# A change to a kernel

A Trainium2 kernel in Tile. Each change is traced through the code before it is run; then its result is given, and at the end why.

## The reference

~~~python
import math
import jax, jax.numpy as jnp
from jax import lax
import numpy as np
D_MODEL = 1024
BATCH = 1
SEQ = 2048
DEPTH = 1
MEM_LEN = 256
ATT_WIDTH = D_MODEL // 2
HEAD_DIM = 64
N_ATT_HEADS = ATT_WIDTH // HEAD_DIM
CONV_WIDTH = D_MODEL - ATT_WIDTH
CONV_K = 3
DILATED_PATTERNS = ((128, 1), (512, 4), (2048, 16))
N_MEM_HEADS = 4
MEM_HEAD_DIM = D_MODEL // N_MEM_HEADS
D_FF = 4 * D_MODEL
NORM_EPS = 1e-6
NEG_INF = -1e30
IN_COLS = 3 * ATT_WIDTH + 3 * CONV_WIDTH
kernel_name = "hybrid_dilated_attn_shortconv_block"
def rms_norm(x, g):
    xf = x.astype(jnp.float32)
    y = xf * lax.rsqrt(jnp.mean(xf * xf, axis=-1, keepdims=True) + NORM_EPS)
    return (y * g.astype(jnp.float32)).astype(x.dtype)
def dilated_window_attention(q, k, v, window, dilation):
    b, s, h, e = q.shape
    steps = window // dilation
    span = steps * dilation
    s_pad = -(-s // span) * span
    nb = s_pad // span
    pad = ((0, 0), (0, s_pad - s), (0, 0), (0, 0))
    def blocks(t):
        return jnp.pad(t, pad).reshape(b, nb, steps, dilation, h, e)
    def with_prev(t):
        prev = jnp.pad(t, ((0, 0), (1, 0), (0, 0), (0, 0), (0, 0), (0, 0)))[:, :-1]
        return jnp.concatenate([prev, t], axis=2)
    qb = blocks(q)
    kk = with_prev(blocks(k))
    vv = with_prev(blocks(v))
    scale = 1.0 / math.sqrt(e)
    scores = jnp.einsum('bnqrhe,bnkrhe->bnrhqk', qb, kk).astype(jnp.float32) * scale
    i = jnp.arange(steps)[:, None]
    j = jnp.arange(2 * steps)[None, :]
    band = (j >= i) & (j <= i + steps)
    has_prev = (jnp.arange(nb) > 0)[:, None, None]
    valid = band[None] & (has_prev | (j[None] >= steps))
    scores = jnp.where(valid[None, :, None, None], scores, NEG_INF)
    lse = jax.nn.logsumexp(scores, axis=-1)
    p = jnp.exp(scores - lse[..., None]).astype(v.dtype)
    o = jnp.einsum('bnrhqk,bnkrhe->bnqrhe', p, vv)
    o = o.reshape(b, s_pad, h, e)[:, :s]
    lse = jnp.transpose(lse, (0, 1, 4, 2, 3)).reshape(b, s_pad, h)[:, :s]
    return o, lse
def short_gated_conv(bg, cg, xc, conv_w):
    u = cg * xc
    up = jnp.pad(u, ((0, 0), (CONV_K - 1, 0), (0, 0)))
    s = u.shape[1]
    conv = sum(up[:, tap:tap + s] * conv_w[tap] for tap in range(CONV_K))
    return bg * conv
def hybrid_mixer(h, w_in, conv_w, g_attn_out, g_conv_out, w_out):
    b, s, _ = h.shape
    proj = h @ w_in
    q, k, v, bg, cg, xc = jnp.split(proj, 6, axis=-1)
    q = q.reshape(b, s, N_ATT_HEADS, HEAD_DIM)
    k = k.reshape(b, s, N_ATT_HEADS, HEAD_DIM)
    v = v.reshape(b, s, N_ATT_HEADS, HEAD_DIM)
    outs, lses = [], []
    for window, dilation in DILATED_PATTERNS:
        o, lse = dilated_window_attention(q, k, v, window, dilation)
        outs.append(o)
        lses.append(lse)
    mix_w = jax.nn.softmax(jnp.stack(lses, axis=0), axis=0)
    attn = jnp.einsum('pbsh,pbshe->bshe', mix_w, jnp.stack(outs, axis=0).astype(jnp.float32))
    attn = attn.astype(h.dtype).reshape(b, s, ATT_WIDTH)
    conv = short_gated_conv(bg, cg, xc, conv_w)
    merged = jnp.concatenate([rms_norm(attn, g_attn_out), rms_norm(conv, g_conv_out)], axis=-1)
    return merged @ w_out
def memory_cross_attention(h, mem_n, w_q_mem, w_kv_mem, w_o_mem):
    b, s, _ = h.shape
    q = (h @ w_q_mem).reshape(b, s, N_MEM_HEADS, MEM_HEAD_DIM)
    kv = mem_n @ w_kv_mem
    k, v = jnp.split(kv, 2, axis=-1)
    k = k.reshape(b, MEM_LEN, N_MEM_HEADS, MEM_HEAD_DIM)
    v = v.reshape(b, MEM_LEN, N_MEM_HEADS, MEM_HEAD_DIM)
    scores = jnp.einsum('bshe,bmhe->bhsm', q, k).astype(jnp.float32) / math.sqrt(MEM_HEAD_DIM)
    p = jax.nn.softmax(scores, axis=-1).astype(v.dtype)
    o = jnp.einsum('bhsm,bmhe->bshe', p, v).reshape(b, s, D_MODEL)
    return o @ w_o_mem
def squared_relu_mlp(h, w_up, w_down):
    a = jax.nn.relu(h @ w_up)
    return (a * a) @ w_down
def setup_inputs(seed: int = 0) -> dict:
    key = jax.random.key(seed)
    ks = jax.random.split(key, 17)
    f32 = jnp.float32
    def dense(k, fan_in, shape, gain=1.0):
        return jax.random.normal(k, shape, f32) * (gain * fan_in ** -0.5)
    def gain(k, n):
        return 1.0 + 0.02 * jax.random.normal(k, (n,), f32)
    return {
        "x": jax.random.normal(ks[0], (BATCH, SEQ, D_MODEL), f32),
        "mem": jax.random.normal(ks[1], (BATCH, MEM_LEN, D_MODEL), f32),
        "g_mix": gain(ks[2], D_MODEL),
        "w_in": dense(ks[3], D_MODEL, (D_MODEL, IN_COLS)),
        "conv_w": dense(ks[4], CONV_K, (CONV_K, CONV_WIDTH)),
        "g_attn_out": gain(ks[5], ATT_WIDTH),
        "g_conv_out": gain(ks[6], CONV_WIDTH),
        "w_out": dense(ks[7], D_MODEL, (D_MODEL, D_MODEL), 0.5),
        "g_xattn": gain(ks[8], D_MODEL),
        "g_mem": gain(ks[9], D_MODEL),
        "w_q_mem": dense(ks[10], D_MODEL, (D_MODEL, D_MODEL)),
        "w_kv_mem": dense(ks[11], D_MODEL, (D_MODEL, 2 * D_MODEL)),
        "w_o_mem": dense(ks[12], D_MODEL, (D_MODEL, D_MODEL), 0.5),
        "g_mlp": gain(ks[13], D_MODEL),
        "w_up": dense(ks[14], D_MODEL, (D_MODEL, D_FF)),
        "w_down": dense(ks[15], D_FF, (D_FF, D_MODEL), 0.5),
        "g_final": gain(ks[16], D_MODEL),
    }
def reference(x, mem, g_mix, w_in, conv_w, g_attn_out, g_conv_out, w_out,
              g_xattn, g_mem, w_q_mem, w_kv_mem, w_o_mem,
              g_mlp, w_up, w_down, g_final):
    for _ in range(DEPTH):
        x = x + hybrid_mixer(rms_norm(x, g_mix), w_in, conv_w, g_attn_out, g_conv_out, w_out)
        x = x + memory_cross_attention(rms_norm(x, g_xattn), rms_norm(mem, g_mem),
                                       w_q_mem, w_kv_mem, w_o_mem)
        x = x + squared_relu_mlp(rms_norm(x, g_mlp), w_up, w_down)
    return rms_norm(x, g_final)
_drawn_inputs = setup_inputs
def setup_inputs(seed=0):
    import zlib
    import numpy as np
    out = dict(_drawn_inputs(seed))
    spreads = {}
    factors = {'g_mix': 3.424,
     'g_attn_out': 8.0,
     'g_conv_out': 8.0,
     'g_xattn': 8.0,
     'g_mem': 8.0,
     'g_mlp': 4.941,
     'g_final': 2.866}
    for name, (base, spread) in spreads.items():
        noise = np.random.default_rng([zlib.crc32(name.encode()), seed]).standard_normal(out[name].shape)
        drawn = base * np.exp(spread * noise) if base else spread * noise
        out[name] = __import__('jax').numpy.asarray(drawn.astype(out[name].dtype))
    for name, factor in factors.items():
        out[name] = (out[name] * factor).astype(out[name].dtype)
    return out
~~~

## The kernel

This version passes the check below. Parts that the changes do not touch are left out, as marked.

~~~python
import concourse.bass as bass
from concourse import mybir
F32 = mybir.dt.float32
F32R = mybir.dt.float32r
AF = mybir.ActivationFunctionType
OP = mybir.AluOpType
AX = mybir.AxisListType
PSUM = bass.MemoryType.PSUM
T, D, FF, J = 2048, 1024, 4096, 256
KC = D // 128
NTB = T // 512
HT = 1024
EPS = 1e-6
NEG = -1e30
QIX = {(pat, l): 2 * pat + l for pat in range(3) for l in range(2)}
NPAGE, NW, NS = 20, 6, 9
def f(ap):
    return ap.bitcast(F32)
class Later:
    def __init__(self):
        self.t, self.n, self.todo = 0, 0, []
    def at(self, d, fn, *args):
        self.todo.append((self.t + d, self.n, fn, args))
        self.n += 1
    def tick(self):
        self.t += 1
        due = sorted(x for x in self.todo if x[0] <= self.t)
        self.todo = [x for x in self.todo if x[0] > self.t]
        for _, _, fn, args in due:
            fn(*args)
    def flush(self):
        while self.todo:
            self.tick()
def body(tc, a, out):
    with tc.manual_schedule():
        _body(tc, a, out)
def _body(tc, a, out):
    nc = tc.nc
    pe, dve, act, pool, sp = nc.tensor, nc.vector, nc.scalar, nc.gpsimd, nc.sync
    cp = tc.alloc_tile_pool(name="const", bufs=1)
    dp = tc.alloc_tile_pool(name="dram", bufs=1, space=bass.MemoryType.DRAM)
    mp = tc.alloc_tile_pool(name="main", bufs=1)
    pp = tc.alloc_tile_pool(name="psum", bufs=1, space=PSUM)
    lt = Later()
    later, tick = lt.at, lt.tick
    def page(shape, dt=F32):
        return mp.tile(shape, dt, name="pg", tag="pg", bufs=NPAGE)
    def w4(shape, dt=F32):
        return mp.tile(shape, dt, name="w4", tag="w4", bufs=NW)
    def s2(shape, dt=F32):
        return mp.tile(shape, dt, name="s2", tag="s2", bufs=NS)
    def bank(shape=(128, 512)):
        return pp.tile(list(shape), F32, name="ps", tag="ps", bufs=8)
    def const(name, shape):
        t = cp.tile(shape, F32, name=name)
        sp.dma_start(t, a[name])
        return t
    vd = dp.tile([3, T, 512], F32, name="vd")
    qkd = dp.tile([4, 8, 128, T], F32, name="qkd")
    cvd = dp.tile([4, 128, T], F32, name="cvd")
    atd = dp.tile([4, 128, T], F32, name="atd")
    x1d = dp.tile([KC, 128, T], F32, name="x1d")
    x2d = dp.tile([KC, 128, T], F32, name="x2d")
    kvd = dp.tile([2, 2, 128, KC, J], F32, name="kvd")
    mzd = dp.tile([4, 2, 3, 2, T], F32, name="mzd")
    btd = dp.tile([4, 3, 2, T], F32, name="btd")
    def split(hi, lo, src, eng=None):
        act.activation(hi, src, AF.Copy)
        (eng or dve).tensor_tensor(lo, src, f(hi), OP.subtract)
    def mm3(ps, items):
        n = len(items)
        for i, (wh, wl, xh, xl) in enumerate(items):
            pe.matmul(ps, wh, xh, start=i == 0, stop=False)
            pe.matmul(ps, wh, xl, start=False, stop=False)
            pe.matmul(ps, wl, xh, start=False, stop=i == n - 1)
    def rsqrt(dst, src, n, width):
        tmp = cp.tile([128, 32], F32, name="tmp", bufs=2)
        ms, s, r, t = (tmp[:, i * n:(i + 1) * n] for i in range(4))
        dve.tensor_scalar(ms, src, 1.0 / width, EPS, OP.mult, OP.add)
        act.activation(s, ms, AF.Sqrt)
        dve.reciprocal(r, s)
        dve.tensor_tensor(t, r, r, OP.mult)
        dve.tensor_tensor(t, t, ms, OP.mult)
        dve.tensor_scalar(t, t, -0.5, 1.5, OP.mult, OP.add)
        dve.tensor_tensor(dst, r, t, OP.mult)
    def rows(acc):
        st = bank()
        n = acc.shape[1] // 128
        for j in range(n):
            pe.matmul(st[:, j:j + 1], acc[:, j * 128:j * 128 + 128], ones, start=True, stop=True)
        return st[:, :n]
    def bcast(r):
        rb = bank()
        n = r.shape[1]
        for j in range(n):
            pe.transpose(rb[:, j * 128:j * 128 + 128], r[:, j:j + 1].to_broadcast([128, 128]), ident)
        return rb[:, :n * 128]
    def rvec():
        return cp.tile([128, 8], F32, name="rvec", bufs=4)
    def addsq(acc, c, eng=None):
        if acc is None:
            acc = s2([128, c.shape[1]])
            act.activation(acc, c, AF.Square)
            return acc
        sq = s2([128, c.shape[1]])
        act.activation(sq, c, AF.Square)
        (eng or pool).tensor_tensor(acc, acc, sq, OP.add)
        return acc
    class Weights:
        def __init__(self, srcs, eng, pair=False, deep=False):
            self.srcs, self.eng, self.pair, self.deep, self.raw, self.hl = srcs, eng, pair, deep, {}, {}
        def load(self, i):
            if i >= len(self.srcs) or i in self.raw:
                return
            if self.pair:
                i -= i % 2
                t = page([128, 2, KC, 128])
                for j in range(2):
                    self.raw[i + j] = t[:, j]
                    sp.dma_start(t[:, j], self.srcs[i + j].rearrange("p (k c) -> p k c", k=KC))
            else:
                self.raw[i] = w4([128, KC, 128])
                sp.dma_start(self.raw[i], self.srcs[i].rearrange("p (k c) -> p k c", k=KC))
        def split(self, i):
            if i < len(self.srcs) and i not in self.hl:
                self.load(i)
                self.hl[i] = w4([128, KC, 128], F32R), w4([128, KC, 128], F32R)
                split(*self.hl[i], self.raw[i], self.eng)
        def get(self, i):
            self.split(i)
            self.load(i + 1)
            self.split(i + 1)
            self.load(i + 2)
            self.load(i + 3)
            if self.pair:
                self.load(i + 4)
            if self.deep:
                self.split(i + 2)
            return self.hl[i]
    xt = {}
    def ld_x(n, pieces=2):
        if n < 8 and n not in xt:
            if n < 2:
                t_ = page([128, KC, 256])
                xt[n] = [t_[:, :4], t_[:, 4:]]
            else:
                xt[n] = [w4([128, 4, 256]) for _ in range(2)]
            if n:
                for i in range(2):
                    sp.dma_start(xt[n][i], a["xT"][:, 4 * i:4 * i + 4, n * 256:n * 256 + 256])
    ld_x(0)
    wvr = [page([128, 4, 512]) for i in range(2)]
    g_mix = cp.tile([128, KC], F32, name="g_mix")
# ... lines 154 to 159 left out
    ones = cp.tile([128, 1], F32, name="ones")
    dve.memset(ones, 1.0)
    dummy = cp.tile([128, 1], F32, name="dummy")
# ... lines 163 to 174 left out
    r1 = cp.tile([128, 16], F32, name="r1")
    r1s = cp.tile([128, 16], F32, name="r1s")
    ss2 = cp.tile([128, 16], F32, name="ss2")
    rc = cp.tile([128, 16], F32, name="rc")
    wv = [[page([128, 4, 512], F32R) for l in range(2)] for i in range(2)]
    H = {}
    rx, rbx, accx = {}, {}, {}
    def xk(n, k):
        return xt[n][k // 4][:, k % 4]
    def stat_sq(n, i):
        if n < 8:
            sq = s2([128, 2, 256])
            act.activation(sq, xt[n][i // 2][:, 2 * (i % 2):2 * (i % 2) + 2], AF.Square)
            accx[n, i] = sq
    def stat_add(n, i):
        if n < 8:
            if i < 3:
                dve.tensor_tensor(accx[n, 0], accx[n, 0], accx[n, i + 1], OP.add)
            else:
                accx[n] = accx[n, 0][:, 0]
                dve.tensor_tensor(accx[n], accx[n], accx[n, 0][:, 1], OP.add)
    def stat_sum(n):
        for i in range(4):
            stat_sq(n, i)
            if i:
                stat_add(n, i - 1)
        stat_add(n, 3)
    def stat_mm(n):
        if n < 8:
            st = rows(accx[n])
            rx[n] = cp.tile([128, 2], F32, name="rx", bufs=4)
            rsqrt(rx[n], st, 2, D)
    def stat_rb(n):
        if n < 8:
            rbx[n] = bcast(rx[n])
    def hslice(k, t0, n, l):
        return H[t0 // 512, k // 4, l][:, k % 4, t0 % 512:t0 % 512 + n]
    def scale_k(n, k):
        if n < 8:
            t0 = n * 256
            for l in range(2):
                if (t0 // 512, k // 4, l) not in H:
                    H[t0 // 512, k // 4, l] = page([128, 4, 512], F32R)
            dve.scalar_tensor_tensor(xk(n, k), xk(n, k), g_mix[:, k:k + 1], rbx[n], op0=OP.mult, op1=OP.mult)
    def split_k(n, k):
        if n < 8:
            split(hslice(k, n * 256, 256, 0), hslice(k, n * 256, 256, 1), xk(n, k), pool)
    def norm_all(n, k0=0, k1=KC):
        for k in range(k0, k1):
            scale_k(n, k)
            split_k(n, k)
    def store_v(b, vs):
        a_, rr = divmod(b, 4)
        sp.dma_start(vd[2, b * 128:b * 128 + 128, :], vs)
        sp.dma_start(vd[1].rearrange("(n rr a u) c -> rr a n u c", n=4, rr=4, a=4)[rr, a_], vs)
        sp.dma_start(vd[0].rearrange("(n r u) c -> r n u c", n=16, r=16)[b], vs)
    def v_block(b, fn=None, *args):
        ps = bank()
        for k in range(KC):
            xh, xl = (hslice(k, b * 128, 128, l) for l in range(2))
            wh, wl = (wv[k // 4][l][:, k % 4] for l in range(2))
            for j, (st_, mv) in enumerate(((xh, wh), (xh, wl), (xl, wh))):
                pe.matmul(ps, st_, mv, start=k == 0 and j == 0, stop=k == KC - 1 and j == 2)
            if fn and k == 3:
                fn(*args)
        return ps
    def v_out(b, ps, scale=1.0):
        vs = s2([128, 512])
        act.activation(vs, ps, AF.Copy, scale=scale)
        later(1, store_v, b, vs)
    def v_outs(n, pss):
        for j in range(2):
            v_out(2 * n + j, pss[j], rx[n][:, j:j + 1])
    XU = {}
    def raw_split(n, k):
        if k == 0:
            XU[n] = [page([128, KC, 256], F32R) for l in range(2)]
        hi, lo = (XU[n][l][:, k] for l in range(2))
        g = g_mix[:, k:k + 1]
        act.activation(hi, xk(n, k), AF.Copy, scale=g)
        dve.scalar_tensor_tensor(lo, xk(n, k), g, f(hi), op0=OP.mult, op1=OP.subtract)
    def raw_v(n, k, pss):
        wh, wl = (wv[k // 4][l][:, k % 4] for l in range(2))
        for j in range(2):
            xh, xl = (XU[n][l][:, k, j * 128:j * 128 + 128] for l in range(2))
            for i, (st_, mv) in enumerate(((xh, wh), (xh, wl), (xl, wh))):
                pe.matmul(pss[j], st_, mv, start=k == 0 and i == 0, stop=k == KC - 1 and i == 2)
    WS = Weights([a["w_in"][i] for i in range(20)], pool)
    pss = [bank(), bank()], [bank(), bank()]
# ... lines 264 to 289 left out
    ps = v_block(4, stat_mm, 3)
# ... lines 291 to 295 left out
    ps = v_block(5, stat_mm, 4)
# ... lines 297 to 312 left out
        ps = v_block(2 * n)
# ... lines 314 to 316 left out
        ps = v_block(2 * n + 1, stat_mm, n + 2)
# ... lines 318 to 335 left out
    def proj(m):
        w = WS.get(m)
        for tb in range(NTB):
            ps = bank()
            mm3(ps, [(w[0][:, k], w[1][:, k], hslice(k, tb * 512, 512, 0), hslice(k, tb * 512, 512, 1))
                     for k in range(KC)])
            yield tb, slice(tb * 512, tb * 512 + 512), ps
            tick()
    def dma(dst, src):
        sp.dma_start(dst, src)
    mem = {}
    def mem_load():
        mem["x"] = page([128, KC, J])
        sp.dma_start(mem["x"], a["memT"])
    def mk(k):
        return mem["x"][:, k]
    def mem_sum():
        acc = None
        for k in range(KC):
            acc = addsq(acc, mk(k), dve)
        mem["acc"] = acc
    def mem_rows():
        st = rows(mem["acc"])
        mem["r"] = rvec()
        rsqrt(mem["r"][:, :2], st, 2, D)
    def mem_scale():
        rb = bcast(mem["r"][:, :2])
        mem["hl"] = [page([128, KC, J], F32R) for l in range(2)]
        for k in range(KC):
            dve.scalar_tensor_tensor(mk(k), mk(k), g_mem[:, k:k + 1], rb, op0=OP.mult, op1=OP.mult)
            split(mem["hl"][0][:, k], mem["hl"][1][:, k], mk(k), pool)
    for pr in range(4):
        for i in range(2):
# ... lines 369 to 373 left out
            if i == 0:
                Q = {(pat, l): page([128, T], F32R) for pat in (0, 1) for l in (0, 1)}
# ... lines 376 to 389 left out
    def conv_rows(tb):
        rsqrt(rc[:, tb * 4:tb * 4 + 4], rows(cacc[tb]), 4, 512)
# ... lines 392 to 394 left out
        for tb, ts, ps in proj(8 + 3 * c):
# ... lines 396 to 399 left out
        for tb, ts, ps in proj(9 + 3 * c):
# ... lines 401 to 408 left out
        for tb, ts, ps in proj(10 + 3 * c):
# ... lines 410 to 418 left out
    K, QT, VT = {}, {}, {}
    def load_q(pr, pat):
        for h in range(2):
            QT[pr, pat, h] = t_ = page([128, T], F32R)
            for l in range(2):
                sp.dma_start(f(t_[l * 64:l * 64 + 64]), qkd[pr, QIX[pat, l], h * 64:h * 64 + 64])
    def load_k(pr, h, i):
        K[pr, h, i] = t_ = page([128, T], F32R)
        src = qkd[pr, 6 + i, h * 64:h * 64 + 64]
        sp.dma_start(f(t_[0:64]), src)
        if pr:
            sp.dma_start(f(t_[64:128]), src)
    def dup_k(h, i):
        dve.tensor_copy(K[0, h, i][64:128], f(K[0, h, i][0:64]))
    def load_v(pr, pat):
        VT[pr, pat] = t_ = page([128, 16, 128])
        sp.dma_start(t_, vd[pat].rearrange("(b q) c -> q b c", q=128)[:, :, pr * 128:pr * 128 + 128])
# ... lines 436 to 440 left out
    def halves(t_, pat):
        if pat == 1:
            return t_.rearrange("p (a h u) -> p h a u", a=4, h=2)
        return t_.rearrange("p (r h u) -> p h r u", r=16, h=2)
    def first(pat, b):
        return pat == 2 or (pat == 1 and b < 4) or (pat == 0 and b == 0)
    def qk(i):
        pr, pat, b = units[i]
        if pat == 2 and b == 0:
            stat[pr] = cp.tile([128, 3, 96], F32, name="stat", bufs=2)
# ... lines 451 to 461 left out
        S = bank()
        Sm = s2([128, 512])
        P = s2([128, 512])
# ... lines 465 to 506 left out
    def kblocks(i):
        pr, pat, b = units[i]
        if first(pat, b):
            return [(0, b)]
        return [(0, b - 4 if pat == 1 else b - 1), (1, b)]
    def tr(i):
        kbs = kblocks(i)
        pt = bank()
        t_ = s2([128, 2, 2, 128])
        for j, (half, _) in enumerate(kbs):
            for h in range(2):
                pe.transpose(pt[:, j * 256 + h * 128:j * 256 + h * 128 + 128],
                             PR[i][:, h * 256 + half * 128:h * 256 + half * 128 + 128], ident)
        w = 256 * len(kbs)
        dve.tensor_copy(t_.rearrange("p i h q -> p (i h q)")[:, :w], pt[:, :w])
        PTT[i] = t_
    def pv(i):
# ... lines 524 to 530 left out
        V = VT[pr, pat]
# ... lines 532 to 547 left out
    def comb_t(pr):
        cb["s"] = ts_ = w4([128, 2, 128])
        for i in range(2):
            tp = bank()[:96, :128]
            pe.transpose(tp, stat[pr][:, 2 * i], ident)
            dve.tensor_copy(ts_[:96, i], tp)
    def comb_st(pr):
        ts_ = cb["s"]
        for i in range(2):
            d = mzd[pr, i]
            for h in range(2):
                sp.dma_start(d[0, h].rearrange("(r b u) -> b r u", r=16, b=16), ts_[h * 16:h * 16 + 16, i])
                sp.dma_start(d[1, h].rearrange("(a b u) -> b a u", a=4, b=16), ts_[32 + h * 16:48 + h * 16, i])
            sp.dma_start(d[2].rearrange("h (b q) -> (h b) q", b=16), ts_[64:96, i])
    def comb_ld(pr):
        cb["w"] = w4([128, 14, 32])
        for i in range(2):
            sp.dma_start(cb["w"][:, i * 3:i * 3 + 3],
                         mzd[pr, i].rearrange("p h t -> p (h t)").rearrange("p (g c) -> g p c", c=32))
    def comb_w(pr, part, eng):
        w = cb["w"]
        M, e, ez = w[:, 12], w[:, 6:9], w[:, 9:12]
# ... lines 570 to 583 left out
    def comb_bt(pr):
        sp.dma_start(btd[pr].rearrange("p h t -> p (h t)").rearrange("p (g c) -> g p c", c=32), cb["w"][:, 6:9])
    def comb_tb(pr, tb, eng, bts):
        ts = slice(tb * 512, tb * 512 + 512)
        N = [NT[pr, i] for i in range(3)]
        for i in range(3):
            eng.tensor_tensor(N[i][:, ts], N[i][:, ts], bts[i], OP.mult)
            if i:
                eng.tensor_tensor(N[0][:, ts], N[0][:, ts], N[i][:, ts], OP.add)
    def comb_ldb(pr, tb, eng, d1, d2):
        ts = slice(tb * 512, tb * 512 + 512)
        b01 = w4([128, 2, 512])
        b2 = w4([128, 2, 512])
        bts = [b01[:, 0], b01[:, 1], b2[:, 0]]
        for h in range(2):
            hs = slice(h * 64, h * 64 + 64)
            sp.dma_start(b01[hs], btd[pr, 0:2, h, ts].unsqueeze(0).to_broadcast([64, 2, 512]))
            sp.dma_start(b2[hs, 0], btd[pr, 2, h:h + 1, ts].to_broadcast([64, 512]))
        later(d1, comb_tb, pr, tb, eng, bts)
        if pr < 3:
            later(d2, dma, atd[pr, :, ts], NT[pr, 0][:, ts])
    def combine(pr):
        last = pr == 3
        eng = dve if last else pool
        for d, fn in zip((1, 1, 4) if last else (1, 2, 4), (comb_t, comb_st, comb_ld)):
# ... lines 609 to 617 left out
    WO = {}
    wraw = {}
    def wo_load(half, j):
        t_ = w4([128, 2, 4, 128])
        for i in range(2):
            wraw[half, 2 * j + i] = t_[:, i]
            sp.dma_start(t_[:, i], a["w_out"][2 * j + i].rearrange("p (k c) -> p k c", k=KC)[:, 4 * half:4 * half + 4])
    def wo_split(half, m, eng=None):
        if m not in WO:
            WO[m] = page([128, 2, KC, 128], F32R)
        ks = slice(4 * half, 4 * half + 4)
        split(WO[m][:, 0, ks], WO[m][:, 1, ks], wraw[half, m], eng)
    yb = {}
    def y_load(i, tb):
        yb[i, tb] = d = {"y": page([128, 4, 512])}
        n = (3, 4)[i]
        sp.dma_start(d["y"][:, :n], (atd, cvd)[i][:n, :, tb * 512:tb * 512 + 512].rearrange("k p t -> p k t"))
        d["k"] = [d["y"][:, k] for k in range(n)]
        if i == 0:
            d["k"].append(NT[3, 0][:, tb * 512:tb * 512 + 512])
        else:
            d["r"] = rc[:, tb * 4:tb * 4 + 4]
    def y_sum(i, tb):
        d = yb[i, tb]
        acc = None
        for k in range(4):
            acc = addsq(acc, d["k"][k], dve)
        d["acc"] = acc
    def y_rows(i, tb):
        d = yb[i, tb]
        st = rows(d["acc"])
        d["r"] = rvec()[:, :4]
        rsqrt(d["r"], st, 4, 512)
    def y_rb(i, tb):
        d = yb[i, tb]
        d["rb"] = bcast(d["r"])
        d["hl"] = [page([128, 4, 512], F32R) for l in range(2)]
    def y_k(i, tb, k, eng):
        d = yb[i, tb]
        y = d["k"][k]
        dve.scalar_tensor_tensor(y, y, g_ac[:, 4 * i + k:4 * i + k + 1], d["rb"], op0=OP.mult, op1=OP.mult)
        split(d["hl"][0][:, k], d["hl"][1][:, k], y, eng)
    def y_scale(i, tb, t0, step=0, eng=pool):
        later(t0, y_rb, i, tb)
        for k in range(4):
            later(t0 + step * (k + 1), y_k, i, tb, k, eng)
    X1 = {}
    def x1_load(tb):
        X1[tb] = [page([128, 4, 512]) for _ in range(2)]
        for i in range(2):
            sp.dma_start(X1[tb][i], a["xT"][:, 4 * i:4 * i + 4, tb * 512:tb * 512 + 512])
    for i in range(2):
        KV = [page([128, KC, J], F32R) for l in range(2)]
# ... lines 671 to 711 left out
    def x1_rows(tb, acc):
        st = rows(acc)
        rsqrt(r1[:, tb * 4:tb * 4 + 4], st, 4, D)
        dve.tensor_scalar(r1s[:, tb * 4:tb * 4 + 4], r1[:, tb * 4:tb * 4 + 4], -1.0 / 16, None, OP.mult)
        dve.tensor_scalar(r1[:, tb * 4:tb * 4 + 4], r1[:, tb * 4:tb * 4 + 4], 1.0 / 16, None, OP.mult)
    KV = {}
    def kv_load(i):
        for l in range(2):
            KV[i, l] = page([128, KC, J], F32R)
            sp.dma_start(f(KV[i, l]), kvd[i, l])
    WS = Weights([a["w_qT"][i] for i in range(8)] + [a["w_o"][i] for i in range(8)], pool, True, True)
    def attn_prep(tb, t0):
        if tb:
            later(t0, y_load, 0, tb)
        later(t0 + 1, y_sum, 0, tb)
        later(t0 + 3, y_rows, 0, tb)
        y_scale(0, tb, t0 + 4)
# ... lines 729 to 775 left out
    A = [[page([128, 2, 1024], F32R) for i in range(4)] for l in range(2)]
    B = [[None] * 4, [None] * 4]
    for h in range(4):
        js = slice(h * J, h * J + J)
        bk = [bank() for i in range(4)]
        for e in range(2):
            wh, wl = WS.get(2 * h + e)
            kh, kl = KV[0, 0][:, 2 * h + e], KV[0, 1][:, 2 * h + e]
            for fc in range(KC):
                ps = bk[fc // 2][:, fc % 2 * J:fc % 2 * J + J]
                for j, (st_, mv) in enumerate(((wh, kh), (wh, kl), (wl, kh))):
                    pe.matmul(ps, st_[:, fc], mv, start=e == 0 and j == 0 and fc % 2 == 0, stop=e == 1 and j == 2,
                              skip_group_check=True)
                if e and fc % 2:
                    for l in range(2):
                        for i in range(2):
# ... lines 792 to 794 left out
                            if l == 0:
                                act.activation(ah, ps, AF.Copy, scale=g)
                            else:
                                dve.scalar_tensor_tensor(al, ps, g, f(ah), op0=OP.mult, op1=OP.subtract)
            tick()
    x1t = {}
    def x1s_load(c):
        if c == 0:
            x1t[c] = [s2([128, 4, 128]) for _ in range(2)]
            for i in range(2):
                sp.dma_start(x1t[c][i], x1d[4 * i:4 * i + 4, :, :128].rearrange("k p t -> p k t"))
        elif c < 16:
            x1t[c] = w4([128, KC, 128])
            sp.dma_start(x1t[c], x1d[:, :, c * 128:c * 128 + 128].rearrange("k p t -> p k t"))
    def x1s_split(c):
        if c == 0:
            raw = x1t[c]
            t_ = page([128, 2, KC, 128], F32R)
            x1t[c] = t_[:, 0], t_[:, 1]
            for i in range(2):
                split(t_[:, 0, 4 * i:4 * i + 4], t_[:, 1, 4 * i:4 * i + 4], raw[i], dve if i else pool)
        elif c < 16:
            raw = x1t[c]
            x1t[c] = w4([128, KC, 128], F32R), w4([128, KC, 128], F32R)
            split(*x1t[c], raw, pool)
    for h in range(4):
        for l in range(2):
            B[l][h] = page([128, 2, 1024], F32R)
        bk = [[bank() for nh in range(2)] for jb in range(2)]
        for e in range(2):
            if (h, e) == (3, 0):
                later(1, x1s_load, 0)
                later(2, x1s_split, 0)
            wh, wl = WS.get(8 + 2 * h + e)
            vh, vl = KV[1, 0][:, 2 * h + e], KV[1, 1][:, 2 * h + e]
            for jb in range(2):
                jl = slice(jb * 128, jb * 128 + 128)
                for nh in range(2):
                    ns = slice(nh * 4, nh * 4 + 4)
                    for j, (st_, mv) in enumerate(((vh, wh), (vh, wl), (vl, wh))):
                        pe.matmul(bk[jb][nh], st_[:, jl], mv[:, ns], start=e == 0 and j == 0, stop=e == 1 and j == 2)
                    if e:
                        cs = slice(nh * 512, nh * 512 + 512)
                        split(B[0][h][:, jb, cs], B[1][h][:, jb, cs], bk[jb][nh])
            tick()
    lt.flush()
    PB, PT5 = {}, {}
    x1s_load(1)
    def scores(c):
# ... lines 844 to 846 left out
        S = [bank(), bank()]
        sm = cp.tile([128, 16], F32, name="small", bufs=3)
        P = [s2([128, 2, J]) for _ in range(2)]
        for n in range(2):
            ns = slice(n * 512, n * 512 + 512)
            mm3(S[n], [(xh[:, k], xl[:, k], A[0][k // 2][:, k % 2, ns], A[1][k // 2][:, k % 2, ns]) for k in range(KC)])
            S4 = S[n].rearrange("p (h j) -> p h j", h=2)
            dve.tensor_reduce(sm[:, 2 * n:2 * n + 2], S4, op=OP.max, axis=AX.X)
            dve.tensor_scalar(sm[:, 4 + 2 * n:6 + 2 * n], sm[:, 2 * n:2 * n + 2], r1s[:, c:c + 1], None, OP.mult)
            for h in range(2):
                act.activation(P[n][:, h], S4[:, h], AF.Exp, bias=sm[:, 4 + 2 * n + h:5 + 2 * n + h], scale=r1[:, c:c + 1],
                               accum_out=sm[:, 8 + 2 * n + h:9 + 2 * n + h])
            dve.reciprocal(sm[:, 12 + 2 * n:14 + 2 * n], sm[:, 8 + 2 * n:10 + 2 * n])
            for h in range(2):
                dve.tensor_scalar(P[n][:, h], P[n][:, h], sm[:, 12 + 2 * n + h:13 + 2 * n + h], None, OP.mult)
        PT5[c] = P
    def trans(c):
        tb, b = divmod(c, 2)
        if b == 0:
            PB[tb] = [page([128, KC, 256], F32R) for l in range(2)]
        bs = slice(b * 128, b * 128 + 128)
        for n in range(2):
            pt = bank((128, 4, 128))
            Pf = PT5[c][n].rearrange("p h j -> p (h j)")
            for i in range(4):
                pe.transpose(pt[:, i], Pf[:, i * 128:i * 128 + 128], ident)
            split(PB[tb][0][:, n * 4:n * 4 + 4, bs], PB[tb][1][:, n * 4:n * 4 + 4, bs], pt)
    def x2_rows(tb, acc):
        st = rows(acc)
        dve.tensor_copy(ss2[:, tb * 2:tb * 2 + 2], st)
    def outp(tb):
        ts = slice(tb * 256, tb * 256 + 256)
        acc = None
        xs = {}
        def ld(m):
            if m < KC:
                xs[m] = s2([128, 2, 256])
                sp.dma_start(xs[m], x1d[m:m + 2, :, ts].rearrange("k p t -> p k t"))
        ld(0)
        for m in range(0, KC, 2):
            ld(m + 2)
            ps = bank()
            for i in range(2):
                mm3(ps[:, i * 256:i * 256 + 256],
                    [(B[0][k // 2][:, k % 2, (m + i) * 128:(m + i) * 128 + 128],
                      B[1][k // 2][:, k % 2, (m + i) * 128:(m + i) * 128 + 128], PB[tb][0][:, k], PB[tb][1][:, k])
                     for k in range(KC)])
            x = xs[m].rearrange("p k t -> p (k t)")
            dve.tensor_tensor(x, ps, x, OP.add)
            for i in range(2):
                acc = addsq(acc, xs[m][:, i])
            later(1, dma, x2d[m:m + 2, :, ts].rearrange("k p t -> p k t"), xs[m])
            tick()
        later(2, x2_rows, tb, acc)
    order = (1, 2, 6, 7, 4, 5, 3)
    X, C, Y, WQ, WP, OP_, S2_ = {}, {}, {}, {}, {}, {}, {}
    ssr, acc_ = {}, {}
    QUAD = [(0, 0), (0, 1), (1, 0), (1, 1)]
    LOOK = 3
    def half(hf, j):
        return slice(hf * HT + j * 512, hf * HT + j * 512 + 512)
    def x_load(hf, i, j):
        X[hf, i, j] = page([128, 4, 512])
        sp.dma_start(X[hf, i, j], x2d[4 * i:4 * i + 4, :, half(hf, j)].rearrange("k p t -> p k t"))
    def x_rs(hf, j):
        ssr[hf, j] = rvec()
        rsqrt(ssr[hf, j][:, :4], ss2[:, hf * 8 + j * 4:hf * 8 + j * 4 + 4], 4, D)
    def x_rb(hf, j):
        ssr["rb", hf, j] = bcast(ssr[hf, j][:, :4])
    def x_scale(hf, j, k):
        x = X[hf, k // 4, j][:, k % 4]
        dve.scalar_tensor_tensor(x, x, g_mlp[:, k:k + 1], ssr["rb", hf, j], op0=OP.mult, op1=OP.mult)
    def y_in(hf, i, j):
        Y[hf, i, j] = page([128, 4, 512])
        sp.dma_start(Y[hf, i, j], x2d[4 * i:4 * i + 4, :, half(hf, j)].rearrange("k p t -> p k t"))
    def w_load(s, i, j):
        if s < 16:
            WQ[s, i, j] = page([128, 4, 512])
            r = s // 2 % 4 * 8 + 4 * i
            sp.dma_start(WQ[s, i, j], a["w_down" if s % 2 else "w_up"][r:r + 4, :, j * 512:j * 512 + 512].rearrange("m p c -> p m c"))
    def w_prep(n):
        if n >= 16 * 28:
            return
        s, r = divmod(n, 28)
        p, m = order[r // 4], r % 4
        a11, a12, a21, a22 = (WQ[s, i, j][:, m] if (s, i, j) in WQ else None for i, j in QUAD)
        if p == 6:
            dve.tensor_tensor(a11, a11, a21, OP.subtract)
            S2_[m] = s2([128, 512])
            dve.tensor_tensor(S2_[m], a22, a11, OP.subtract)
        if p == 5:
            dve.tensor_tensor(a21, a21, a22, OP.add)
        if p == 3:
            dve.tensor_tensor(S2_[m], a12, S2_[m], OP.subtract)
        src = {1: a11, 2: a12, 6: S2_.get(m), 7: a11, 4: a22, 5: a21, 3: S2_.get(m)}[p]
        WP[n] = t_ = w4([128, 2, 4, 128], F32R)
        split(t_[:, 0].rearrange("p k c -> p (k c)"), t_[:, 1].rearrange("p k c -> p (k c)"), src, pool if m % 2 else dve)
    def o_prep(o, k):
        if o >= 16 * 7:
            return
        s, r = divmod(o, 7)
        p, hf = order[r], s // 8
        down = s % 2
        if k == 0:
            OP_[o] = OP_[o - 2] if p == 4 else [page([128, 4, 512], F32R) for l in range(2)]
        hi, lo = (OP_[o][l][:, k] for l in range(2))
        b11, b12, b21, b22 = (C[s - 1, i, j][:, k] if down else X[hf, i, j][:, k] for i, j in QUAD)
        t_ = None
        if p == 6 and down:
            dve.tensor_tensor(b12, b22, b12, OP.subtract)
            dve.tensor_tensor(b11, b11, b12, OP.add)
        elif p in (4, 5) or (p in (6, 7) and not down):
            t_ = s2([128, 512])
            if down:
                dve.tensor_tensor(t_, b21 if p == 4 else b22, b11, OP.subtract)
            elif p == 4:
                dve.tensor_tensor(t_, b21, f(hi), OP.subtract)
                dve.tensor_tensor(t_, t_, f(lo), OP.subtract)
            elif p == 5:
                dve.tensor_tensor(t_, b12, b11, OP.subtract)
            else:
                dve.tensor_tensor(t_, b22, b12, OP.subtract)
                if p == 6:
                    dve.tensor_tensor(t_, t_, b11, OP.add)
        src = {1: b11, 2: b21, 6: b11, 7: b12, 4: None, 5: None, 3: b22}[p] if t_ is None else t_
        split(hi, lo, src, pool if k % 2 else dve)
    DST = {1: (0, 0), 2: (0, 0), 6: (0, 1), 7: (1, 1), 4: (1, 0), 5: (1, 1), 3: (0, 1)}
    DONE = (2, 4, 5, 3)
    bk = {}
    def mlp_mm(n, cols=slice(0, 512), mid=None):
        s, r = divmod(n, 28)
        p, m = order[r // 4], r % 4
        if cols.start == 0:
            if p in (1, 2, 5):
                bk[p, m] = bank()
        ps = bk[{6: 1, 7: 1, 4: 1, 3: 5}.get(p, p), m][:, cols]
        wt, o = WP[n], OP_[n // 4]
        for k in range(4):
            for j, (l, x) in enumerate(((0, 0), (0, 1), (1, 0))):
                pe.matmul(ps, wt[:, l, k], o[x][:, k, cols], start=k == 0 and j == 0 and p in (1, 2, 5),
                          stop=k == 3 and j == 2, skip_group_check=True)
            if mid and k == 1:
                mid()
        return ps
    def up_out(n, ps):
        s, r = divmod(n, 28)
        p, m = order[r // 4], r % 4
        i, j = DST[p]
        if (s, i, j) not in C:
            C[s, i, j] = page([128, 4, 512])
        c = C[s, i, j][:, m]
        if p in (1, 6, 7):
            act.activation(c, ps, AF.Copy)
            return
        if p == 4:
            act.activation(c, ps, AF.Relu)
        else:
            dve.tensor_tensor(c, ps, c, OP.add)
            act.activation(c, c, AF.Relu)
        act.activation(c, c, AF.Square)
    def fin_rows(hf, j):
        st = rows(acc_[hf, j])
        ssr["f", hf, j] = rvec()
        rsqrt(ssr["f", hf, j][:, :4], st, 4, D)
    def fin_rb(hf, j):
        ssr["fb", hf, j] = bcast(ssr["f", hf, j][:, :4])
    def fin_m(hf, j, k):
        y = Y[hf, k // 4, j][:, k % 4]
        dve.scalar_tensor_tensor(y, y, g_fin[:, k:k + 1], ssr["fb", hf, j], op0=OP.mult, op1=OP.mult)
        if k % 4 == 3:
            sp.dma_start(out[k - 3:k + 1, :, half(hf, j)].rearrange("k p t -> p k t"), Y[hf, k // 4, j])
    def final(hf, j):
        later(1, fin_rows, hf, j)
        later(2, fin_rb, hf, j)
        for k in range(KC):
            later(3 + k // 2, fin_m, hf, j, k)
    def down_out(n, ps):
        s, r = divmod(n, 28)
        p, m, hf = order[r // 4], r % 4, s // 8
        i, j = DST[p]
        y = Y[hf, i, j][:, m]
        dve.tensor_tensor(y, ps, y, OP.add)
        if s % 8 == 7 and p in DONE:
            acc_[hf, j] = addsq(acc_.get((hf, j)), y, dve)
            if (p, m) in ((4, 3), (3, 3)):
                final(hf, j)
            if hf == 1 and j == 1:
                act.activation(y, y, AF.Copy, scale=g_fin[:, 4 * i + m:4 * i + m + 1])
    for c in range(16):
        scores(c)
        if c >= 1:
            trans(c - 1)
        if c >= 3 and c % 2 == 1 and c < 15:
            outp((c - 3) // 2)
    later(0, x_rs, 0, 0)
    later(0, x_load, 0, 0, 0)
    later(0, x_load, 0, 1, 0)
    later(0, w_load, 0, 0, 0)
    later(1, trans, 15)
    later(1, x_load, 0, 0, 1)
    later(1, x_load, 0, 1, 1)
    later(2, x_rb, 0, 0)
    for k in range(KC):
        later(2 + k // 4, x_scale, 0, 0, k)
    later(2, w_load, 0, 0, 1)
    later(3, x_rs, 0, 1)
    later(4, x_rb, 0, 1)
    for k in range(KC):
        later(4 + k // 4, x_scale, 0, 1, k)
    for k in range(4):
        later(4 + k, o_prep, 0, k)
    for n in range(LOOK):
        later(5 + n, w_prep, n)
    later(7, w_load, 0, 1, 0)
    later(7, w_load, 0, 1, 1)
    outp(6)
    outp(7)
    def step(n):
        s, r = divmod(n, 28)
        p, m = order[r // 4], r % 4
        w_prep(n + LOOK)
        o_prep(n // 4 + 1, m)
        ps = mlp_mm(n)
        (down_out if s % 2 else up_out)(n, ps)
        if m == 0 and p == 4:
            w_load(s + 1, 0, 0)
        if p == 3 and m == 1:
            w_load(s + 1, 0, 1)
            w_load(s + 1, 1, 0)
            w_load(s + 1, 1, 1)
        if s % 8 == 0 and (p, m) in ((4, 0), (4, 2), (5, 0), (5, 2)):
            y_in(s // 8, *{(4, 0): (0, 0), (4, 2): (1, 0), (5, 0): (0, 1), (5, 2): (1, 1)}[p, m])
        if s == 7:
            if (p, m) == (1, 0):
                for i, j in QUAD:
                    x_load(1, j, i)
                x_rs(1, 0)
                x_rs(1, 1)
            if (p, m) == (6, 0):
                for j in range(2):
                    later(1, x_rb, 1, j)
                    for k in range(KC):
                        later(1 + j * 4 + k // 2, x_scale, 1, j, k)
        tick()
    for n in range(16 * 28 - 1):
        step(n)
    n = 16 * 28 - 1
    bk["st"] = bank()
    rv, sq, rbs = ([mk_() for _ in range(2)] for mk_ in (rvec, lambda: s2([128, 256]), lambda: s2([128, 256])))
    rbp = [None] * 2
    def last_mm(h, mid=None):
        cs = slice(h * 256, h * 256 + 256)
        y = Y[1, 0, 1][:, 3, cs]
        dve.tensor_tensor(y, mlp_mm(n, cs, mid), y, OP.add)
        act.activation(sq[h], y, AF.Square)
    def last_rows(h):
        st = bk["st"]
        for j in range(2):
            c = 2 * h + j
            pe.matmul(st[:, c:c + 1], acc_[1, 1][:, c * 128:c * 128 + 128], ones, start=True, stop=False)
            pe.matmul(st[:, c:c + 1], sq[h][:, j * 128:j * 128 + 128], ones, start=False, stop=True)
        rsqrt(rv[h][:, :2], st[:, 2 * h:2 * h + 2], 2, D)
    def last_rb(h):
        rbp[h] = bcast(rv[h][:, :2])
        act.activation(rbs[h], rbp[h], AF.Copy)
    def last_out(h, *work):
        cs = slice(h * 256, h * 256 + 256)
        hs = slice(HT + 512 + h * 256, HT + 768 + h * 256)
        for (i, j), eng in work:
            for m in (2 * j, 2 * j + 1):
                y = Y[1, i, 1][:, m, cs]
                if (i, m) == (0, 3):
                    dve.scalar_tensor_tensor(y, y, g_fin[:, 3:4], rbp[h], op0=OP.mult, op1=OP.mult)
                else:
                    eng.tensor_tensor(y, y, rbs[h] if eng is pool else rbp[h], OP.mult)
            k = 4 * i + 2 * j
            sp.dma_start(out[k:k + 2, :, hs].rearrange("k p t -> p k t"), Y[1, i, 1][:, 2 * j:2 * j + 2, cs])
    last_mm(0)
    last_mm(1, lambda: last_rows(0))
    last_rb(0)
    last_out(0, ((0, 0), dve), ((1, 0), pool))
    last_rows(1)
    last_rb(1)
    last_out(0, ((0, 1), dve), ((1, 1), pool))
    last_out(1, ((0, 0), dve), ((1, 1), pool), ((0, 1), dve), ((1, 0), dve))
    lt.flush()
    pp.release()
# ... lines 1134 to 1136 left out
def _layouts(inp):
    import numpy as np
    n = {k: np.asarray(v) for k, v in inp.items()}
    u, r = np.meshgrid(np.arange(128), np.arange(16))
    perm = (16 * u + r).reshape(-1)
    o = {}
    def feat(m):
        return np.ascontiguousarray(m.reshape(-1, 128, m.shape[1]).transpose(1, 0, 2))
    def mtiles(w):
        k, m = w.shape
        return np.ascontiguousarray(w.reshape(k // 128, 128, m // 128, 128).transpose(2, 1, 0, 3)
                                    .reshape(m // 128, 128, k))
    def col(g):
        return np.ascontiguousarray(g.reshape(-1, 128).T)
# ... lines 1151 to 1153 left out
    t = mtiles(w)
    order = []
    for i in range(4):
        order += [i, 4 + i]
    for i in range(4):
        order += [16 + i, 20 + i, 12 + i]
    o["w_in"] = np.ascontiguousarray(t[order])
    o["w_v"] = feat(w[:, 1024:1536])
    o["w_out"] = mtiles(n["w_out"])
# ... lines 1163 to 1172 left out
    def mask(qi, ki, kb, cur):
        ok = ((kb == cur - 1) & (ki >= qi)) | ((kb == cur) & (ki <= qi))
        return np.where(ok, np.float32(0), np.float32(NEG)).astype(np.float32)
    ms = []
    q = np.arange(128)
    k = np.arange(256)
    qi1 = (16 * (q % 8) + q // 8)[:, None]
    ki1 = (16 * (k % 8) + k // 16)[None]
    kb1 = ((k // 8) % 2)[None]
    qi2 = (4 * (q % 32) + q // 32)[:, None]
    ki2 = (4 * (k % 32) + k // 64)[None]
    kb2 = ((k // 32) % 2)[None]
    ms = [mask(qi1, ki1, kb1, 1), mask(qi2, ki2, kb2, 1),
          np.where(q[None] <= q[:, None], np.float32(0), np.float32(NEG)).astype(np.float32)]
    o["masks"] = np.ascontiguousarray(np.concatenate(ms, 1))
    return o, perm
def kernel(**inputs):
# ... lines 1190 to 1195 left out
    aps = {n: nc.dram_tensor(n, v.shape, mybir.dt.from_np(v.dtype), kind="ExternalInput").ap()
           for n, v in arrays.items()}
    out = nc.dram_tensor("out_0_dram", (KC, 128, T), F32, kind="ExternalOutput").ap()
    with tile.TileContext(nc) as tc:
# ... lines 1200 to 1206 left out
~~~

## The check

Each version is built for the chip and then run in the instruction-level simulator with its race detector on. The run must end, and the outputs must be finite and agree with the reference within bounds. A version can fail by a data race, a semaphore race, a deadlock, NaN or inf, wrong values, a read of memory that it has not written, or a refusal by the build. The simulator fills memory that was never written with NaN and refuses most reads of bytes that still belong to an earlier tile. Tile gives a tile its slot at its first write; tiles of one tag take their slots in the order in which the code first writes them, while other ready work may be reordered; a deadlock over slots is found when the kernel is built.

## Change 1, to the kernel above

~~~diff
--- before.py
+++ after.py
@@ -899,10 +899,16 @@
             tick()
         later(2, x2_rows, tb, acc)
     order = (1, 2, 6, 7, 4, 5, 3)
-    X, C, Y, WQ, WP, OP_, S2_ = {}, {}, {}, {}, {}, {}, {}
+    X, C, Y, WQ, WP, OP_, S2_, TS = {}, {}, {}, {}, {}, {}, {}, {}
     ssr, acc_ = {}, {}
     QUAD = [(0, 0), (0, 1), (1, 0), (1, 1)]
-    LOOK = 3
+    LOOK = 4
+    W_ENG = (pool, dve, pool, pool)
+    O_ENG = (dve, dve, dve, dve)
+    WSUM = ({3: (-2, -1, 2, 4), 2: (-2, 0, 3, 5), 1: (10, 13, 14, 17), 4: (18, 19, 20, 21)},
+            {3: (-2, -1, 4, 5), 2: (-2, -1, 4, 5), 1: (14, 15, 16, 17), 4: (18, 19, 20, 21)})
+    OSUM = ({3: (7, 7, 8, 8), 4: (11, 11, 12, 12), 1: (15, 15, 16, 16)},
+            {3: (0, 1, 2, 3), 2: (0, 1, 2, 3), 4: (6, 7, 8, 9), 1: (10, 11, 12, 13)})
     def half(hf, j):
         return slice(hf * HT + j * 512, hf * HT + j * 512 + 512)
     def x_load(hf, i, j):
@@ -924,52 +930,80 @@
             WQ[s, i, j] = page([128, 4, 512])
             r = s // 2 % 4 * 8 + 4 * i
             sp.dma_start(WQ[s, i, j], a["w_down" if s % 2 else "w_up"][r:r + 4, :, j * 512:j * 512 + 512].rearrange("m p c -> p m c"))
-    def w_prep(n):
-        if n >= 16 * 28:
-            return
+    def quads(s, m):
+        return (WQ[s, i, j][:, m] for i, j in QUAD)
+    def w_hi(n):
         s, r = divmod(n, 28)
-        p, m = order[r // 4], r % 4
-        a11, a12, a21, a22 = (WQ[s, i, j][:, m] if (s, i, j) in WQ else None for i, j in QUAD)
-        if p == 6:
+        m = r % 4
+        p = order[r // 4]
+        src = S2_[m] if p in (6, 3) else WQ[s, *{1: (0, 0), 2: (0, 1), 7: (0, 0), 4: (1, 1), 5: (1, 0)}[p]][:, m]
+        WP[n] = t_ = w4([128, 2, 4, 128], F32R)
+        hi, lo = (t_[:, l].rearrange("p k c -> p (k c)") for l in range(2))
+        act.activation(hi, src, AF.Copy)
+        WP["lo", n] = lo, src, hi
+    def w_lo(n, eng):
+        lo, src, hi = WP.pop(("lo", n))
+        eng.tensor_tensor(lo, src, f(hi), OP.subtract)
+    def w_sum(s, i, m):
+        a11, a12, a21, a22 = quads(s, m)
+        if i == 3:
             dve.tensor_tensor(a11, a11, a21, OP.subtract)
+        if i == 2:
             S2_[m] = s2([128, 512])
             dve.tensor_tensor(S2_[m], a22, a11, OP.subtract)
-        if p == 5:
+        if i == 1:
             dve.tensor_tensor(a21, a21, a22, OP.add)
-        if p == 3:
+        if i == 4:
             dve.tensor_tensor(S2_[m], a12, S2_[m], OP.subtract)
-        src = {1: a11, 2: a12, 6: S2_.get(m), 7: a11, 4: a22, 5: a21, 3: S2_.get(m)}[p]
-        WP[n] = t_ = w4([128, 2, 4, 128], F32R)
-        split(t_[:, 0].rearrange("p k c -> p (k c)"), t_[:, 1].rearrange("p k c -> p (k c)"), src, pool if m % 2 else dve)
-    def o_prep(o, k):
-        if o >= 16 * 7:
-            return
+    def o_sum(s, i, k):
+        b11, b12, b21, b22 = ((C[s - 1, i_, j][:, k] for i_, j in QUAD) if s % 2 else
+                              (X[s // 8, i_, j][:, k] for i_, j in QUAD))
+        if s % 2:
+            x, y, op, to = {3: (b22, b12, OP.subtract, b12), 2: (b11, b12, OP.add, b11),
+                            4: (b21, b11, OP.subtract, b21), 1: (b22, b11, OP.subtract, b11)}[i]
+        else:
+            x, y, op = {3: (b12, b11, OP.subtract), 4: (b21, b12, OP.subtract), 1: (b22, b12, OP.subtract)}[i]
+            to = TS[s, i, k] = s2([128, 512])
+        dve.tensor_tensor(to, x, y, op)
+    def o_hi(o, k):
         s, r = divmod(o, 7)
-        p, hf = order[r], s // 8
-        down = s % 2
+        p = order[r]
         if k == 0:
-            OP_[o] = OP_[o - 2] if p == 4 else [page([128, 4, 512], F32R) for l in range(2)]
+            OP_[o] = [page([128, 4, 512], F32R) for l in range(2)]
+        if s % 2:
+            src = C[s - 1, *{1: (0, 0), 2: (1, 0), 6: (0, 0), 7: (0, 1), 4: (1, 0), 5: (0, 0), 3: (1, 1)}[p]][:, k]
+        elif p in (7, 4, 5):
+            src = TS[s, {7: 3, 4: 4, 5: 1}[p], k]
+        else:
+            src = X[s // 8, *{1: (0, 0), 2: (1, 0), 6: (0, 1), 3: (1, 1)}[p]][:, k]
         hi, lo = (OP_[o][l][:, k] for l in range(2))
-        b11, b12, b21, b22 = (C[s - 1, i, j][:, k] if down else X[hf, i, j][:, k] for i, j in QUAD)
-        t_ = None
-        if p == 6 and down:
-            dve.tensor_tensor(b12, b22, b12, OP.subtract)
-            dve.tensor_tensor(b11, b11, b12, OP.add)
-        elif p in (4, 5) or (p in (6, 7) and not down):
-            t_ = s2([128, 512])
-            if down:
-                dve.tensor_tensor(t_, b21 if p == 4 else b22, b11, OP.subtract)
-            elif p == 4:
-                dve.tensor_tensor(t_, b21, f(hi), OP.subtract)
-                dve.tensor_tensor(t_, t_, f(lo), OP.subtract)
-            elif p == 5:
-                dve.tensor_tensor(t_, b12, b11, OP.subtract)
-            else:
-                dve.tensor_tensor(t_, b22, b12, OP.subtract)
-                if p == 6:
-                    dve.tensor_tensor(t_, t_, b11, OP.add)
-        src = {1: b11, 2: b21, 6: b11, 7: b12, 4: None, 5: None, 3: b22}[p] if t_ is None else t_
-        split(hi, lo, src, pool if k % 2 else dve)
+        act.activation(hi, src, AF.Copy)
+        OP_["lo", o, k] = lo, src, hi
+    def o_lo(o, k, eng):
+        lo, src, hi = OP_.pop(("lo", o, k))
+        eng.tensor_tensor(lo, src, f(hi), OP.subtract)
+    plan = {}
+    def put(n, *job):
+        plan.setdefault(n, []).append(job)
+    for n in range(16 * 28):
+        put(n - LOOK, w_hi, n)
+        if n % 4 == 0:
+            for k in range(4):
+                put(n - 4 + k // 2, o_hi, n // 4, k)
+    for n in range(16 * 28):
+        put(n - LOOK + 1, w_lo, n, W_ENG[n % 4])
+        if n % 4 == 0:
+            for k in range(4):
+                put(n - 3 + k // 2, o_lo, n // 4, k, O_ENG[k])
+    for s in range(16):
+        at = WSUM[s % 2], OSUM[s % 2]
+        for fn, tab in ((w_sum, WSUM[s % 2]), (o_sum, OSUM[s % 2])):
+            for i, steps in tab.items():
+                for m, d in enumerate(steps):
+                    put(max(28 * s + d, 0), fn, s, i, m)
+    def ahead(n):
+        for fn, *args in plan.pop(n, ()):
+            fn(*args)
     DST = {1: (0, 0), 2: (0, 0), 6: (0, 1), 7: (1, 1), 4: (1, 0), 5: (1, 1), 3: (0, 1)}
     DONE = (2, 4, 5, 3)
     bk = {}
@@ -1053,27 +1087,31 @@
     later(4, x_rb, 0, 1)
     for k in range(KC):
         later(4 + k // 4, x_scale, 0, 1, k)
-    for k in range(4):
-        later(4 + k, o_prep, 0, k)
-    for n in range(LOOK):
-        later(5 + n, w_prep, n)
+    for n in range(-LOOK, 0):
+        later(8 + n, ahead, n)
     later(7, w_load, 0, 1, 0)
     later(7, w_load, 0, 1, 1)
     outp(6)
     outp(7)
+    def x_sum(hf, k):
+        b11, b12, b21, b22 = (X[hf, i, j][:, k] for i, j in QUAD)
+        dve.tensor_tensor(b12, b22, b12, OP.subtract)
+        dve.tensor_tensor(b12, b11, b12, OP.add)
+    for k in range(4):
+        later(8 + k, x_sum, 0, k)
+    pss = {}
+    def done(n):
+        (down_out if n // 28 % 2 else up_out)(n, pss.pop(n))
+    LOADS = {13: (0, 0), 19: (1, 1), 21: (1, 0), 22: (0, 1)}
     def step(n):
         s, r = divmod(n, 28)
         p, m = order[r // 4], r % 4
-        w_prep(n + LOOK)
-        o_prep(n // 4 + 1, m)
-        ps = mlp_mm(n)
-        (down_out if s % 2 else up_out)(n, ps)
-        if m == 0 and p == 4:
-            w_load(s + 1, 0, 0)
-        if p == 3 and m == 1:
-            w_load(s + 1, 0, 1)
-            w_load(s + 1, 1, 0)
-            w_load(s + 1, 1, 1)
+        if n:
+            done(n - 1)
+        ahead(n)
+        pss[n] = mlp_mm(n)
+        if r in LOADS:
+            w_load(s + 1, *LOADS[r])
         if s % 8 == 0 and (p, m) in ((4, 0), (4, 2), (5, 0), (5, 2)):
             y_in(s // 8, *{(4, 0): (0, 0), (4, 2): (1, 0), (5, 0): (0, 1), (5, 2): (1, 1)}[p, m])
         if s == 7:
@@ -1087,10 +1125,14 @@
                     later(1, x_rb, 1, j)
                     for k in range(KC):
                         later(1 + j * 4 + k // 2, x_scale, 1, j, k)
+                for k in range(4):
+                    later(10 + k, x_sum, 1, k)
         tick()
     for n in range(16 * 28 - 1):
         step(n)
     n = 16 * 28 - 1
+    done(n - 1)
+    ahead(n)
     bk["st"] = bank()
     rv, sq, rbs = ([mk_() for _ in range(2)] for mk_ in (rvec, lambda: s2([128, 256]), lambda: s2([128, 256])))
     rbp = [None] * 2
~~~

### Trace

1. Hunks in order.
 - `LOOK` goes 3 to 4. `TS`, `W_ENG`, `O_ENG`, `WSUM` and `OSUM` are new.
 - `w_prep` becomes `w_hi`/`w_lo`/`w_sum` (tags w4 and s2, `WQ` edited in place).
 - `o_prep` becomes `o_hi`/`o_lo`/`o_sum` (tag pg for `OP_`, tag s2 for `TS`, `C` edited in place).
 - `plan`/`put`/`ahead` hold the timetable.
 - The start-up `later` calls now run `ahead(-4..-1)`.
 - `x_sum` is new and edits `X[hf,0,1]` in place.
 - `done(n-1)` delays the PSUM read by one step, and `LOADS` moves the weight loads.
 - `x_sum(1,k)` is added at s=7, and the tail gets `done(n - 1)` and `ahead(n)`.

2. Group positions inside s: p1 r0-3, p2 r4-7, p6 r8-11, p7 r12-15, p4 r16-19, p5 r20-23, p3 r24-27. `w_hi` runs at r-4 and `w_lo` at r-3. For a group starting at r, `o_hi` runs at r-4 (k 0,1) and r-3 (k 2,3), and `o_lo` one step later. Within one step all hi jobs come first, then lo jobs, then sums, by the order of the `put` loops.

3. Weight sums. Does `a11 -= a21` overtake the p1 read? `w_lo` of m=0..3 is at -3,-2,-1,0, and the sums are at -2,-1,2,4 (even) or -2,-1,4,5 (odd), all later. For s=0 the `max(..., 0)` clip moves early ones to 0, with i=3 put before i=2. `S2_[m]` is written by step 5 at the latest, while p6 reads it at 4+m: m=0 at -2 or 0, m=1 at 0 or -1, m=2 at 3 or 4 against 6, m=3 at 5 against 7. `a21 += a22` at 10,13,14,17 (even) or 14,15,16,17 (odd) precedes p5 hi at 16..19. `S2_ = a12 - S2_` at 18..21 precedes p3 hi at 20..23 and follows p6 lo at 5..8. These are right.

4. Weight reloads. (0,0) is last read by p7 lo at step 12 and loaded at 13. (1,1) is last read by `w_sum` i=1 at 17, loaded at 19. (1,0) is last read by p5 lo at 20, loaded at 21. (0,1) is last read at 21, loaded at 22. No slot is waited for by its own later reader.

5. Down operands (odd s). `b12 = b22-b12` and `b11 += b12` at 0..3; `C[..,0,1][3]` is finished by `done` at odd step 0, ahead of `ahead(n)`. p1 lo ended at -2. p6 hi at 4,5 reads the summed b11. p7 reads b12 at 8,9. `b21 -= b11` at 6..9 comes after p2 lo at 1,2 and before p4 hi at 12,13. `b11 = b22-b11` at 10..13 precedes p5 hi at 16,17. The values equal the old ones.

6. Up operands (even s), algebra. Old p6 is T = b22-b12+b11. `x_sum` makes b12 := T. Then p7 = T-b11 = b22-b12, p4 = b21-T, p5 = b22-T = b12-b11. All match, provided b12 already holds T when read. The first read of it under that meaning is `o_hi` for p6: `X[s // 8, *{... 6: (0, 1) ...}[p]]`, at steps 4,4,5,5.

7. When does `x_sum(0, k)` run? Let t0 be the clock when `later(0, x_rs, 0, 0)` is called. `outp(6)` and `outp(7)` each loop `range(0, KC, 2)` with a `tick()`, four ticks apiece, so the clock is t0+8 after them. `later(8 + k, x_sum, 0, k)` stands after `outp(7)`, and `at` stores `self.t + d`, giving t0+16+k. `step(n)` ends with the tick that brings the clock to t0+9+n. So `x_sum(0, k)` is issued at the end of step 7+k: 7, 8, 9, 10.

8. Compare with `ahead`. `later(8 + n, ahead, n)` was called before `outp(6)`, so `ahead(-4)` is at t0+4 and `ahead(-1)` at t0+7, with step 0 following at clock t0+8. `ahead(4)` therefore runs at clock t0+12, well before t0+16. At steps 4 and 5, `act.activation(hi, src, AF.Copy)` reads the original scaled b12, and `w`-style lo at 5,5,6,6 also uses it. Tile orders accesses by program order, so the later `x_sum` simply waits for these reads. It does not feed them.

9. Could another line put T in b12 earlier? The old in-loop sums are removed, `o_sum` on even s writes only `TS`, and `x_scale` only normalises. None does. For s=0, group p6 multiplies by b12 instead of b22-b12+b11.

10. The p7 operand too: `OSUM[0][3]` at 7,7,8,8. k=0,1 run inside step 7, before the tick ending it. k=2,3 run in step 8, while `x_sum` for k=2 and 3 come at the ends of 9 and 10. All four are b12-b11, not b22-b12. p4 (11,12) and p5 (15,16) come after step 10 and are right.

11. Half 1: `later(10 + k, x_sum, 1, k)` at s=7, r=8 falls due at the ends of steps 17..20, after the last `x_scale` (delay 8), and before s=8. This half is right, as are s=2,4,6, since b12 then holds T.

12. Slots, briefly. w4: allocation at n-4 until mm n, five live of 6. pg: X 4, WQ 4, C 4, Y 4 and two pairs of `OP_` (4) make 20 of 20; a pair is allocated once the group two back has finished its matmuls. s2: four `S2_` plus four `TS` is 8 of 9, and `TS` i=4 at 11 follows p7 lo at 10; s=7 has four `S2_`, two accumulators and one square, 7.

13. PSUM with the one-step delay: p1 banks 4 plus p2 or p5 banks 4 at most. p2 bank m is read by `done` at 5+m; p1 bank m is last read by `done` at 17+m, after p4. `done(n-1)` for p1 is issued long before p6 accumulates on the same bank. No cycle appears.

14. All changed elementwise ops on Pool (`w_lo`) take SBUF operands only, so no PSUM rule is broken. `x_sum` writes finite values in written tiles, so NaN and unwritten reads do not arise.

15. Weighing: the certain fault is step 8. For tokens 0..1023, the first of four hidden chunks has two of seven products built from the wrong operand, in the bank used by p6, p7, p4 and the quadrants (0,1), (1,0), (1,1). That is an order-one error in a quarter of the MLP sum. It is independent of engine timing, because the issue order is fixed by the code. Nothing found stops the build or races. Forecast: it runs to the end with finite, wrong output.

Verdict before the run: it gives wrong values (chance of passing: 4 in 100).

### Result

The version gave wrong values.

~~~text
output 0 (1, 2048, 1024): relative error 6.947e-01 (under 2e-2 is asked for); farthest at (0, 1588, 784): 7.184763431549072 for -8.551484107971191
~~~

## Trying a fix

Steps 7 and 8 found this. Output 0, error 6.947e-01: by `perm`, token 1588 = 16*99+4 is column 611, and feature 784 is tile 6, so quadrant (1,1) of half 0. The `x_sum(0, k)` line must fall due after `x_scale` and before `ahead(4)`.

~~~diff
--- before.py
+++ after.py
@@ -1099,5 +1099,5 @@
         dve.tensor_tensor(b12, b11, b12, OP.add)
     for k in range(4):
-        later(8 + k, x_sum, 0, k)
+        later(k, x_sum, 0, k)
     pss = {}
     def done(n):
~~~

With the clock at t0+8, the four sums are now issued at the ends of steps 0, 0, 1 and 2. The last `x_scale` fell due at t0+5, and the first reader of the summed quadrant is step 4. Nothing in steps 0 to 3 needs the old values. No tile is added, so slot counts stay; only VectorE work moves earlier. A second wrong operand could have been hidden, but the remaining algebra and half 1 check out. Chance of passing: 92 in 100.

The patched version passed the check.

The run confirms that the only fault the check saw is gone; the patched version was not run on a chip. The patch cures it: T is formed before its first reader, and no part of the change is given up. Half 1 has its own delay, `later(10 + k, x_sum, 1, k)`, and needs no mending. The step from `perm` to column 611 rests on a guess that left-out lines of `kernel` reorder the tokens by it.

## Why change 1 failed

The rule comes from the code: under Tile, which orders conflicting accesses by program order, a read gets whatever was issued before it. `later` counts from the clock at the call, so the same delay means another step once eight ticks have passed. The original kernel formed T in `o_prep` immediately before `split`, so no delay could part them. A chip would compute the same wrong numbers, since the order is in the program.

The trace in hindsight. Steps 7 and 8 decided it, and step 10 found the second wrong operand; a recount of their steps gives the same figures.

Step 15 is false in "For tokens 0..1023". Those are device columns; `perm = (16 * u + r).reshape(-1)` gives column r*128+u to token 16u+r. They are likely the tokens whose remainder by 16 is below 8, as the reordering in `kernel` is left out.

The pass of the patched version, which differs from the failing one in one line, settles for the simulator the doubts closed in steps 3 to 5 and 11 to 13.

To carry over. When an inline computation becomes an in-place update scheduled by a relative delay, convert that delay to an absolute step from the clock where the call stands, and see that it comes after the last write and the last read of the old value and before the first planned read of the updated value, separately for each place that schedules it.
